# Hybrid delta-rule and gated-recurrence block with output projection and feed-forward

A Trainium2 kernel in Tile, and a series of changes to it. Each change is traced through the code, then its result is given.

The kernel loads a transposed input and streams weight tiles through `wpool`, splitting each weight into a rounded `hi` and a remainder `lo` so that float32r matmuls keep nearly full precision. `project` and `project_tokens` accumulate over 16 contraction blocks in PSUM, while `squares` and `row_scales` build the row normalisation that is applied afterwards. Head routines mix the projections on TensorE, VectorE, ScalarE and GpSimd, and the output projection and feed-forward follow in new PSUM pools. Each tag shares a fixed number of slots; the scheduler orders reads, writes and slot reuse from the recorded accesses of each tile.

## The inputs

The reference program's inputs, by name, type and shape:

~~~text
x: float32 [1, 256, 2048]
w_in: float32 [1, 2048, 8208]
conv_w: float32 [1, 4, 3072]
gdn_a_log: float32 [1, 8]
gdn_dt_bias: float32 [1, 8]
gdn_norm_w: float32 [1, 128]
hgrn_lb_logits: float32 [2, 1024]
hgrn_norm_w: float32 [1, 128]
w_out: float32 [1, 2048, 2048]
norm_mix_w: float32 [1, 2048]
norm_ffn_w: float32 [1, 2048]
w_ff1: float32 [1, 2048, 8192]
w_ff2: float32 [1, 8192, 2048]
norm_final_w: float32 [2048]
~~~

## The kernel

This version passes the check below. Parts that the changes do not touch are left out, as marked.

~~~python
from contextlib import ExitStack
import concourse.bass as bass
import concourse.tile as tile
from concourse import mybir
from concourse._compat import with_exitstack
F32 = mybir.dt.float32
F32R = mybir.dt.float32r
AF = mybir.ActivationFunctionType
ALU = mybir.AluOpType
AX = mybir.AxisListType
PSUM = bass.MemoryType.PSUM
DRAM = bass.MemoryType.DRAM
P = 128
T = 256
D = 2048
KT = D // P
DFF = 8192
NH = 8
CH = 64
EPS = 1e-6
NKEEP = 130
LEVELS = (32, 16, 8, 4, 2)
NL = len(LEVELS)
NM = NL + 1
_CONST_COLS = {}
def _constants():
# ... lines 27 to 35 left out
    b = np.arange(32)[None, :]
    for n, m in enumerate(LEVELS[1:] + (1,)):
        hm[:, n if m > 1 else NM - 1] = (a // (2 * m) == b // (2 * m)) & (a % (2 * m) < m) & (b % (2 * m) >= m)
    hm[:, NM - 2] = a == b
    parts = {
# ... lines 41 to 56 left out
    for name, v in parts.items():
        _CONST_COLS[name] = (at, at + v.shape[1])
        at += v.shape[1]
        cols.append(np.asarray(v, np.float32))
    return np.ascontiguousarray(np.concatenate(cols, 1))
RB, UB, MXB = 2, 1, 2
SOLVE_AT, INVERT_AT = 9, 7
@with_exitstack
def hybrid_block(ctx: ExitStack, tc: tile.TileContext, x, xt, w_in, w_ab, params, w_out, w_ff1, w_ff2,
                 norm_final_w, consts, out):
    nc = tc.nc
    PE, ACT, DVE, POOL, SP = nc.tensor, nc.scalar, nc.vector, nc.gpsimd, nc.sync
    def view(ap, off, dims):
        return bass.AP(ap.tensor, ap.offset + off, [list(ap.ap[0])] + [list(d) for d in dims])
    nc.scalar.preload_act_table_set("natural_log_exp_and_others")
    cpool = ctx.enter_context(tc.tile_pool(name="cpool", bufs=1))
    wpool = ctx.enter_context(tc.tile_pool(name="wpool", bufs=3))
    spool = ctx.enter_context(tc.tile_pool(name="spool", bufs=3))
    bpool = ctx.enter_context(tc.tile_pool(name="bpool", bufs=1))
    dpool = ctx.enter_context(tc.tile_pool(name="dpool", bufs=1, space=DRAM))
    yctx = ExitStack()
    hpool = yctx.enter_context(tc.tile_pool(name="hpool", bufs=1))
    ypool = yctx.enter_context(tc.tile_pool(name="ypool", bufs=1))
    NYA = 12
    yTa = ypool.tile([P, NYA, 2 * T], F32R, tag="yT", name="yTa")
    mctx = ExitStack()
    mp = mctx.enter_context(tc.tile_pool(name="mp", bufs=1))
    psM = mctx.enter_context(tc.tile_pool(name="psM", bufs=MXB, space=PSUM))
    psP = mctx.enter_context(tc.tile_pool(name="psP", bufs=2, space=PSUM))
    def wtile():
        return wpool.tile([P, 2048], F32, tag="w", name="w")
    def acc_p(tag):
        return psP.tile([P, 512], F32, tag=tag, name="acc")
    def mx(name):
        return psM.tile([P, 512], F32, tag="mx", name=name)
    def sv(name):
        return psM.tile([P, 512], F32, tag="sv", name=name, bufs=4 - MXB)
    def split(w, n, hi=None, lo=None, pieces=1, eng=DVE):
        if hi is None:
            hi = spool.tile([P, n], F32R, tag="hi", name="hi")
            lo = spool.tile([P, n], F32R, tag="lo", name="lo")
        if pieces == 1:
            ACT.copy(hi, w)
            eng.tensor_tensor(out=lo, in0=w, in1=hi.bitcast(F32), op=ALU.subtract)
        else:
            for i in range(pieces):
                s = slice(i * n // pieces, (i + 1) * n // pieces)
                split(w[:, s], None, hi[:, s], lo[:, s], eng=eng)
        return hi, lo
    big = hpool.tile([P, 2 * D], F32, tag="h", name="big")
    x3 = big.rearrange("p (k t) -> p k t", k=KT)
    cst = cpool.tile([P, NKEEP], F32, tag="cst", name="cst")
    cst_a = mp.tile([P, consts.shape[1] - NKEEP], F32, tag="cst", name="cst_a")
    prm = cpool.tile([P, NPARAM], F32, tag="prm", name="prm")
    w_first = [wtile() for _ in range(2)]
    ACT.dma_start(prm, params)
    def load(eng, dst, src, pieces):
        for a, b in pieces:
            eng.append((dst[:, a:b], src[:, a:b]))
    xs, ws = [], []
    load(xs, x3, xt, [(2 * n, 2 * n + 2) for n in range(8)])
    load(ws, w_first[0], w_in[0], [(512 * n, 512 * n + 512) for n in range(4)])
    load(ws, w_first[1], w_in[1], [(512 * n, 512 * n + 512) for n in range(4)])
    for a, b in zip(xs, ws):
        SP.dma_start(*a)
        SP.dma_start(*b)
    wab = mp.tile([P, KT, 16], F32, tag="Xt", name="wab")
    def C(name):
        a, b = _CONST_COLS[name]
        return cst[:, a:b] if b <= NKEEP else cst_a[:, a - NKEEP:b - NKEEP]
    ident, ones = C("ident"), C("ones")
    eps = C("eps")
    cols, cw = prm[:, 0:50], prm[:, 50:146]
    hp = prm[:, 146:162].rearrange("p (a h) -> p a h", a=2)
    xT = bpool.tile([P, KT, 2 * T], F32R, tag="xT", name="xT")
    rB = cpool.tile([P, T], F32, tag="rB", name="rB")
    junk = mp.tile([P, 1024], F32, tag="big", name="junk")
    sums = mp.tile([P, 1024], F32, tag="u", name="sums")
    def to_T(dst, k, pt, wcol):
        ACT.activation(dst[:, k, 0:T], pt, AF.Copy, scale=wcol)
        DVE.scalar_tensor_tensor(out=dst[:, k, T:2 * T], in0=pt, scalar=wcol,
                                 in1=dst[:, k, 0:T].bitcast(F32), op0=ALU.mult, op1=ALU.subtract)
    warm = mx("warm")
    POOL.memset(sums[:, 0:P], 0.0)
    for _ in range(11):
        PE.matmul(warm[:, 0:P], lhsT=sums[:, 0:P], rhs=sums[:, 0:P], start=True, stop=True)
    for k in range(KT):
        to_T(xT, k, x3[:, k, :], cols[:, k:k + 1])
    ones_r = cpool.tile([P, P], F32R, tag="ones_r", name="ones_r")
    def squares(c, after):
        t = junk if c else sums
        DVE.tensor_copy(t[:, 0:1], after)
        ACT.activation(t, big[:, c * 1024:(c + 1) * 1024], AF.Square)
        if c:
            DVE.tensor_tensor(out=sums, in0=sums, in1=junk, op=ALU.add)
        if c == 3:
            DVE.tensor_copy(ones_r[:, 0:1], after)
            DVE.tensor_copy(ones_r, ones)
    gnw = cpool.tile([P, 4], F32, tag="gnw", name="gnw")
    rcol = gnw[:, 2:4]
    def row_scales():
        for n in (512, 256):
            DVE.tensor_tensor(out=sums[:, 0:n], in0=sums[:, 0:n], in1=sums[:, n:2 * n], op=ALU.add)
        prb = mx("prb")
        PE.matmul(prb[:, 0:T], lhsT=ones, rhs=sums[:, 0:T], start=True, stop=True)
        for hf in range(2):
            PE.matmul(prb[:, T + hf:T + hf + 1], lhsT=sums[:, hf * P:(hf + 1) * P], rhs=ones[:, 0:1],
                      start=True, stop=True)
        ACT.activation(rB, prb[:, 0:T], AF.Ln, bias=eps, scale=1.0 / D)
        ACT.activation(rB, rB, AF.Exp, scale=-0.5)
        ACT.activation(rcol, prb[:, T:T + 2], AF.Ln, bias=eps, scale=1.0 / D)
        ACT.activation(rcol, rcol, AF.Exp, scale=-0.5)
    par = cpool.tile([P, 6, NH], F32, tag="par", name="par")
    lb, oml = par[:, 0, :], par[:, 1, :]
    def sigmoid_parts(u, r, n):
        ACT.activation(u, r, AF.Abs)
        ACT.activation(u, u, AF.Exp, scale=-1.0)
        ACT.activation(u, u, AF.Ln, bias=1.0)
    def parameters():
        l0, l1 = cols[:, 34:42], cols[:, 42:50]
        DVE.tensor_tensor(out=par[:, 2, :], in0=l0, in1=l1, op=ALU.max)
        DVE.tensor_tensor(out=par[:, 3, :], in0=l0, in1=par[:, 2, :], op=ALU.subtract)
        DVE.tensor_tensor(out=par[:, 4, :], in0=l1, in1=par[:, 2, :], op=ALU.subtract)
        ACT.activation(par[:, 3:5, :], par[:, 3:5, :], AF.Exp)
        DVE.tensor_tensor(out=par[:, 5, :], in0=par[:, 3, :], in1=par[:, 4, :], op=ALU.add)
        DVE.reciprocal(par[:, 5, :], par[:, 5, :])
        DVE.tensor_tensor(out=lb, in0=par[:, 3, :], in1=par[:, 5, :], op=ALU.mult)
        DVE.tensor_scalar(oml, lb, -1.0, 1.0, ALU.mult, ALU.add)
        DVE.tensor_scalar(gnw[:, 0:1], cols[:, 32:33], float(P) ** -0.5, None, ALU.mult)
        DVE.tensor_copy(gnw[:, 1:2], cols[:, 33:34])
    gate = cpool.tile([P, 2, 16], F32, tag="gate", name="gate")
    nsc = cpool.tile([P, 6, NH], F32, tag="nsc", name="nsc")
    def gates():
        ab = spool.tile([P, KT, 2, 16], F32R, tag="hi", name="ab")
        split(wab, None, ab[:, :, 0, :], ab[:, :, 1, :])
        pab = mx("pab")
        for k in range(KT):
            PE.matmul(pab[0:32, :], lhsT=ab[:, k].rearrange("p s c -> p (s c)"), rhs=xT[:, k, :],
                      start=(k == 0), stop=(k == KT - 1))
        abt = mp.tile([32, 2 * T], F32, tag="uz", name="abt")
        DVE.tensor_tensor(out=abt.rearrange("p (a t) -> p a t", a=2), in0=pab[0:32, :].rearrange("p (a t) -> p a t", a=2),
                          in1=rB[0:32, :].unsqueeze(1).to_broadcast([32, 2, T]), op=ALU.mult)
        pg = mx("pg")
        for hf in range(2):
# ... lines 201 to 204 left out
        raw = mp.tile([P, 2, 16], F32, tag="raw", name="raw")
        u = mp.tile([P, 2, 16], F32, tag="gu", name="gu")
# ... lines 207 to 211 left out
        ea = mp.tile([P, NH], F32, tag="ea", name="ea")
        ACT.activation(ea, hp[:, 0, :], AF.Exp)
        sp = mp.tile([P, 2, NH], F32, tag="sp", name="sp")
# ... lines 215 to 217 left out
        DVE.scalar_tensor_tensor(out=u[:, :, NH:], in0=raw[:, :, NH:], scalar=0.0, in1=u[:, :, NH:],
                                 op0=ALU.min, op1=ALU.subtract)
        ACT.activation(gate[:, :, NH:], u[:, :, NH:], AF.Exp)
        pn = mx("pn")
        g0, g1 = gate[:, 0, 0:NH], gate[:, 1, 0:NH]
        def red(n, *terms):
            for i, (m, g) in enumerate(terms):
                PE.matmul(pn[:, n * NH:(n + 1) * NH], lhsT=m, rhs=g, start=(i == 0), stop=(i == len(terms) - 1))
        red(0, (C("m0"), g0))
        red(1, (C("m1"), g0))
        red(2, (C("m2"), g0))
        red(3, (C("m2"), g0), (ones[0:CH], gate[0:CH, 1, 0:NH]))
        red(4, (C("m0"), g1))
        red(5, (C("m1"), g1))
        DVE.tensor_copy(nsc.rearrange("p a h -> p (a h)"), pn[:, 0:48])
        pr = mx("pgr")
        for hf in range(2):
            PE.matmul(pr[0:NH, hf * P:(hf + 1) * P], lhsT=gate[:, hf, 0:NH], rhs=C("upper"), start=True, stop=True)
        gr = mp.tile([NH, T], F32, tag="A", name="gr")
        ACT.copy(gr, pr[0:NH, 0:T])
        POOL.dma_start(scr_g, gr)
    tiles = [0]
    held_back = []
    def w_next():
        n = tiles[0]
        tiles[0] += 1
        if n < 2:
            return w_first[n], n
        w = wtile()
        if n == 2:
            for c in range(4):
                SP.dma_start(w[:, c * 512:(c + 1) * 512], w_in[n][:, c * 512:(c + 1) * 512])
        else:
            SP.dma_start(w, w_in[n])
        if n == 3:
            SP.dma_start(cst, consts[:, 0:NKEEP])
            SP.dma_start(cst_a, consts[:, NKEEP:])
            SP.dma_start(wab, w_ab)
        return w, n
    def halves_of(w, n):
        for q in range(2):
            hi, lo = split(w[:, q * 1024:(q + 1) * 1024], 1024, pieces=2 if n < 3 else 1)
            if n in (2, 3):
                squares(2 * (n - 2) + q, lo[:, 0:1].bitcast(F32))
            yield q, hi, lo
    def project(dsts, eng, bank):
        ng = len(dsts)
        accs = [bank() for _ in range(ng)]
        for kh in range(ng):
            w, n = w_next()
            for q, hi, lo in halves_of(w, n):
                hi = hi.rearrange("p (k g c) -> p k g c", g=ng, c=P)
                lo = lo.rearrange("p (k g c) -> p k g c", g=ng, c=P)
                for kk in range(8 // ng):
                    k = (2 * kh + q) * (8 // ng) + kk
                    for g in range(ng):
                        PE.matmul(accs[g], lhsT=hi[:, kk, g, :], rhs=xT[:, k, :], start=(k == 0), stop=False)
                        PE.matmul(accs[g][:, T:], lhsT=lo[:, kk, g, :], rhs=xT[:, k, 0:T],
                                  start=False, stop=(k == KT - 1))
        for g in range(ng):
            lot = mp.tile([P, T], F32, tag="lot", name="lot", bufs=2)
            ACT.copy(lot, accs[g][:, T:])
            if n < 3:
                DVE.tensor_tensor(out=dsts[g], in0=accs[g][:, 0:T], in1=lot, op=ALU.add)
                held_back.append(dsts[g])
            else:
                DVE.tensor_tensor(out=lot, in0=accs[g][:, 0:T], in1=lot, op=ALU.add)
                eng.tensor_tensor(out=dsts[g], in0=lot, in1=rB, op=ALU.mult)
    tok = [None]
    def project_tokens(c):
        if c == 0:
            tok[0] = [acc_p("tok") for _ in range(2)]
        accs = tok[0]
        w, n = w_next()
        for q, hi, lo in halves_of(w, n):
            for kk in range(2):
                k = c * 4 + q * 2 + kk
                cs = slice(kk * 512, (kk + 1) * 512)
                for hf in range(2):
                    for a, ww in ((0, hi), (T, hi), (0, lo)):
                        PE.matmul(accs[hf], lhsT=xT[:, k, a + hf * P:a + hf * P + P], rhs=ww[:, cs],
                                  start=(k == 0 and a == 0 and ww is hi), stop=(k == KT - 1 and ww is lo))
        if n == 3:
            row_scales()
            for dst in held_back:
                POOL.tensor_tensor(out=dst, in0=dst, in1=rB, op=ALU.mult)
    def tokens_out(dst):
        for hf in range(2):
            ACT.activation(dst[:, hf, :], tok[0][hf], AF.Copy, scale=rcol[:, hf:hf + 1])
    def silu(Z):
        u = mp.tile([P, 512], F32, tag="uz", name="uz")
        if len(Z.shape) == 3:
            u = u.rearrange("p (a c) -> p a c", a=2)
        sigmoid_parts(u, Z, 512)
        DVE.scalar_tensor_tensor(out=u, in0=Z, scalar=0.0, in1=u, op0=ALU.min, op1=ALU.subtract)
        ACT.activation(u, u, AF.Exp)
        DVE.tensor_tensor(out=Z, in0=Z, in1=u, op=ALU.mult)
    PA0 = big[:, 0:5 * 768].rearrange("p (n a t) -> p n a t", n=5, a=2)
    PA1 = mp.tile([P, 3, 2, 384], F32, tag="PA1", name="PA1")
    def PA(hd):
        return PA0[:, hd] if hd < 5 else PA1[:, hd - 5]
    V = mp.tile([P, NH, 2, P], F32, tag="V", name="V")
    SZ = mp.tile([P, 2, 2, 512], F32, tag="SZ", name="SZ")
    scr_g = dpool.tile([NH, T], F32, tag="scr_g", name="scr_g")
    scr_a = dpool.tile([NH, 2, 4, 32, 32], F32, tag="scr_a", name="scr_a")
    HB = 16
    scr_x = dpool.tile([NH * 8, 2, HB * HB], F32, tag="scr_x", name="scr_x")
    def gdn_project(hd):
        pre = mp.tile([P, 4, T], F32, tag="gx", name="pre").rearrange("p a t -> p (a t)")[:, 0:3 * (T + 3)]
        pre = pre.rearrange("p (a t) -> p a t", a=3)
        POOL.memset(pre[:, :, 0:3], 0.0)
        project((pre[:, 0, 3:], pre[:, 1, 3:]), POOL, lambda: acc_p("acc"))
        project((pre[:, 2, 3:],), POOL, lambda: sv("accv"))
        project_tokens(hd % 4)
        if hd % 4 == 3:
            tokens_out(SZ[:, hd // 4])
            for hf in range(2):
                silu(SZ[:, hd // 4, hf])
        return pre
    def gdn_mix(hd, pre):
        R = mp.tile([P, 3, T], F32, tag="R", name="R", bufs=RB)
        for i in range(3):
            def wc(j):
                n = j * 24 + i * 8 + hd
                return cw[:, n:n + 1]
            ACT.activation(R[:, i, :], pre[:, i, 3:], AF.Copy, scale=wc(3))
            for j in range(3):
                DVE.scalar_tensor_tensor(out=R[:, i, :], in0=pre[:, i, j:j + T], scalar=wc(j), in1=R[:, i, :],
                                         op0=ALU.mult, op1=ALU.add)
        u = mp.tile([P, 3, T], F32, tag="u", name="u", bufs=UB)
        sigmoid_parts(u, R, 3 * T)
        DVE.scalar_tensor_tensor(out=u, in0=R, scalar=0.0, in1=u, op0=ALU.min, op1=ALU.subtract)
        ACT.activation(u, u, AF.Exp)
        DVE.tensor_tensor(out=R, in0=R, in1=u, op=ALU.mult)
        pv = mx("pv")
        for hf in range(2):
            PE.transpose(pv[:, hf * P:(hf + 1) * P], R[:, 2, hf * P:(hf + 1) * P], ident)
        ACT.copy(V[:, hd].rearrange("p f e -> p (f e)"), pv[:, 0:T])
        shi = mp.tile([P, 2 * T], F32R, tag="Xn", name="shi")
        slo = mp.tile([P, 2 * T], F32R, tag="Yd", name="slo")
        ACT.activation(shi, R[:, 0:2, :].rearrange("p a t -> p (a t)"), AF.Square)
        DVE.tensor_tensor(out=u[:, 0:2, :], in0=R[:, 0:2, :], in1=R[:, 0:2, :], op=ALU.mult)
        POOL.tensor_tensor(out=slo, in0=u[:, 0:2, :].rearrange("p a t -> p (a t)"), in1=shi.bitcast(F32), op=ALU.subtract)
        pss = mx("pss")
        PE.matmul(pss, lhsT=ones_r, rhs=shi, start=True, stop=False)
        PE.matmul(pss, lhsT=ones_r, rhs=slo, start=False, stop=True)
        ri = u[:, 0:2, :].rearrange("p a t -> p (a t)")
        ACT.activation(ri, pss, AF.Ln, bias=eps)
# ... lines 366 to 368 left out
        big2 = mp.tile([P, 1024], F32, tag="big", name="dt")
        dt, pg = big2[:, 0:384], big2[:, 512:512 + T]
        POOL.dma_start(pg, scr_g[hd:hd + 1, :].to_broadcast([P, T]))
        DVE.tensor_tensor(out=dt[:, 0:T].rearrange("p (a t) -> p a t", t=CH),
                          in0=pg[:, 0:T].rearrange("p (a t) -> p a t", t=CH),
# ... lines 374 to 390 left out
        for b in range(4):
            POOL.dma_start(scr_a[hd, :, b].rearrange("t s c -> s t c"),
                          view(PA(hd)[32 * b:32 * b + 32, 1, :], 32 * b, [[256, 2], [1, 32]]))
    yTb = {}
    def yT(k, a, b):
        return yTa[:, k, a:b] if k < NYA else yTb[0][:, k - NYA, a:b]
    def finish_heads(h0, nh, po, sz, group, scale, bank):
        if h0 >= NYA and not yTb:
            yTb[0] = ypool.tile([P, 2 * NH - NYA, 2 * T], F32R, tag="yb", name="yTb")
        ss = mp.tile([P, 2, nh], F32, tag=f"ss{nh}", name="ss")
        sq = mp.tile([P, P], F32, tag=f"fsq{nh}", name="fsq")
        at = [(hf, n, slice(n * P, (n + 1) * P)) for hf in range(2) for n in range(nh)]
        for hf, n, c in at:
            ACT.activation(sq, po[:, hf, c], AF.Square, accum_out=ss[:, hf, n:n + 1])
# ... lines 405 to 410 left out
        for hf, n, c in at:
            PE.transpose(pt[:, n * T + hf * P:n * T + hf * P + P], sz[:, hf, c], ident)
        src, hs = (yTa, h0) if h0 < NYA else (yTb[0], h0 - NYA)
        pt = pt.rearrange("p (a t) -> p a t", a=nh)
        hi, lo = src[:, hs:hs + nh, 0:T], src[:, hs:hs + nh, T:]
        ACT.activation(hi, pt, AF.Copy, scale=gnw[:, group:group + 1])
        DVE.scalar_tensor_tensor(out=lo, in0=pt, scalar=gnw[:, group:group + 1], in1=hi.bitcast(F32), op0=ALU.mult,
                                 op1=ALU.subtract)
    NB = 2 * NH
    def gdn_invert():
        X = mp.tile([P, HB, HB], F32, tag="X", name="X")
        for n in range(2):
            POOL.dma_start(X[64 * n:64 * n + 64], bass.AP(scr_a.tensor, scr_a.offset + n * HB * 33,
                                                          [[1024, 64], [32, HB], [1, HB]]))
        tmp = mp.tile([P, 64], F32, tag="Xt", name="Xt")
        POOL.affine_select(out=X, in_=X, compare_op=ALU.is_gt, fill=0.0, base=0, pattern=[[-1, HB], [1, HB]],
                           channel_multiplier=0)
        POOL.memset(view(X[:, 0, 0:1], 0, [[HB + 1, HB]]), 1.0)
        for j in range(HB - 1):
            nr, ncol = HB - 1 - j, j + 1
            t3 = tmp[:, 0:nr * ncol].rearrange("p (i m) -> p i m", i=nr)
            POOL.tensor_tensor(out=t3, in0=X[:, j, j + 1:].unsqueeze(2).to_broadcast([P, nr, ncol]),
                               in1=X[:, j, 0:ncol].unsqueeze(1).to_broadcast([P, nr, ncol]), op=ALU.mult)
            POOL.tensor_tensor(out=X[:, j + 1:, 0:ncol], in0=X[:, j + 1:, 0:ncol], in1=t3, op=ALU.subtract)
        POOL.affine_select(out=X, in_=X, compare_op=ALU.is_ge, fill=0.0, base=0, pattern=[[1, HB], [-1, HB]],
                           channel_multiplier=0)
        for n in range(2):
            POOL.dma_start(scr_x[:, n], X[64 * n:64 * n + 64].rearrange("p i m -> p (i m)"))
        Xq = mp.tile([P, NB, HB], F32, tag="Xt", name="Xq")
        for n in range(2):
            POOL.dma_start(Xq[64 * n:64 * n + 64], bass.AP(scr_x.tensor, scr_x.offset + n * 64 * HB,
                                                           [[HB, 64], [8 * HB * HB, NB], [1, HB]]))
        return Xq
    def gdn_solve(Xq):
        Xn = mp.tile([P, NB, 32], F32, tag="Xn", name="Xn")
        Yd = mp.tile([P, NB, 32], F32, tag="Yd", name="Yd")
        for n in range(2):
            DVE.tensor_scalar(Xn[:, :, n * HB:(n + 1) * HB], Xq, C("half")[:, n:n + 1], None, ALU.mult)
        DVE.transpose(Yd.rearrange("p a m -> p (a m)"), Xn.rearrange("p a m -> p (a m)"))
        pQ = sv("pQ")
        pq = [pQ[:, 256 * n:256 * n + 256].rearrange("p (i m) -> p i m", m=HB) for n in range(2)]
        Q4 = [slice(32 * b, 32 * b + 32) for b in range(4)]
        for i in range(NB):
            for b, r in enumerate(Q4):
                PE.matmul(pq[0][r, i, :], lhsT=PA(i // 2)[r, 1, i % 2 * T + 32 * b:i % 2 * T + 32 * b + 32],
                          rhs=Xn[r, i, 0:HB], start=True, stop=True, tile_position=(32 * b, 32 * b))
        Pm = mp.tile([P, NB, HB], F32, tag="Xt", name="Pm")
        ACT.activation(Pm, pq[0], AF.Copy, scale=C("half")[:, 2:3])
        for i in range(NB):
            for b, r in enumerate(Q4):
                PE.matmul(pq[1][r, i, :], lhsT=Yd[r, i, :], rhs=Pm[r, i, :], start=True, stop=True,
                          tile_position=(32 * b, 32 * b))
        DVE.tensor_tensor(out=Xn[:, :, 0:HB], in0=pq[1], in1=Xn[:, :, 0:HB], op=ALU.add)
        DVE.transpose(Yd.rearrange("p a m -> p (a m)"), Xn.rearrange("p a m -> p (a m)"))
        Y = ypool.tile([P, NB, P], F32, tag="yb", name="Y")
        XP = mp.tile([P, NB, 64], F32, tag="X", name="XP")
        X6, P6 = XP[0:64], XP
        POOL.memset(Y, 0.0)
        POOL.memset(X6, 0.0)
        for b in range(4):
            DVE.tensor_copy(Y[32 * b:32 * b + 32, :, 32 * b:32 * b + 32], Yd[32 * b:32 * b + 32])
        for b in range(2):
            DVE.tensor_copy(X6[32 * b:32 * b + 32, :, 32 * b:32 * b + 32], Xn[32 * b:32 * b + 32])
        def amat(i, rows, c):
            hd, t = divmod(i, 2)
            return PA(hd)[rows, 1, t * T + c.start:t * T + c.stop]
        pP, pX = sv("pP"), sv("pX")
        Pn = Xn
        LH = [(64 * u, 64 * u + 32, slice(64 * u, 64 * u + 32), slice(64 * u + 32, 64 * u + 64)) for u in range(2)]
# ... lines 480 to 491 left out
        for i in range(NB):
            PE.matmul(pX[32:64, 32 * i:32 * i + 32], lhsT=Yd[32:64, i, :], rhs=Pn[32:64, i, :],
                      start=True, stop=True, tile_position=(32, 32))
        ACT.copy(X6[32:64, :, 0:32], pX[32:64, :].rearrange("p (a m) -> p a m", m=32))
        for half in range(2):
            pp = sv("pp")
            hs = slice(8 * half, 8 * half + 8)
            for n in range(8):
                i = 8 * half + n
                PE.matmul(pp[64:128, 64 * n:64 * n + 64], lhsT=amat(i, slice(0, 64), slice(64, 128)), rhs=X6[:, i, :],
                          start=True, stop=True, tile_position=(0, 64))
            ACT.activation(P6[64:128, hs].rearrange("p a m -> p (a m)"), pp[64:128, :], AF.Copy, scale=-1.0)
# ... lines 504 to 508 left out
        for q in range(NH // 4):
            hs = slice(4 * q, 4 * q + 4)
            pw = sv("pw0")
            for n in range(4):
                hd = 4 * q + n
                PE.matmul(pw[:, n * P:(n + 1) * P], lhsT=Y[:, 2 * hd, :], rhs=V[:, hd, 0, :], start=True, stop=True)
            ACT.copy(V[:, hs, 0, :], pw.rearrange("p (a e) -> p a e", a=4))
            pr = sv("pr")
            for n in range(4):
                hd = 4 * q + n
                PE.matmul(pr[:, n * P:(n + 1) * P], lhsT=PA(hd)[:, 1, P:T], rhs=V[:, hd, 0, :], start=True, stop=True)
            DVE.tensor_tensor(out=V[:, hs, 1, :], in0=V[:, hs, 1, :], in1=pr.rearrange("p (a e) -> p a e", a=4),
                              op=ALU.subtract)
            pw = sv("pw1")
            for n in range(4):
                hd = 4 * q + n
                PE.matmul(pw[:, n * P:(n + 1) * P], lhsT=Y[:, 2 * hd + 1, :], rhs=V[:, hd, 1, :], start=True, stop=True)
            ACT.copy(V[:, hs, 1, :], pw.rearrange("p (a e) -> p a e", a=4))
        for pair in range(NH // 2):
            po = sv("po").rearrange("p (f c) -> p f c", f=2)
            for n in range(2):
                hd, c = 2 * pair + n, slice(n * P, (n + 1) * P)
                PE.matmul(po[:, 0, c], lhsT=PA(hd)[:, 0, 0:P], rhs=V[:, hd, 0, :], start=True, stop=True)
                PE.matmul(po[:, 1, c], lhsT=PA(hd)[:, 0, P:T], rhs=V[:, hd, 0, :], start=True, stop=False)
                PE.matmul(po[:, 1, c], lhsT=PA(hd)[:, 0, T:384], rhs=V[:, hd, 1, :], start=False, stop=True)
            finish_heads(2 * pair, 2, po, SZ[:, pair // 2, :, pair % 2 * T:pair % 2 * T + T], 0, 1.0 / P, sv)
    ig = [None]
    def hgrn_project(hd):
        R = mp.tile([P, 3, T], F32, tag="R", name="R", bufs=RB)
        project((R[:, 0, :], R[:, 1, :]), DVE, lambda: acc_p("acc"))
        for c in range(2):
            project_tokens(hd % 2 * 2 + c)
        if hd % 2 == 1:
            ig[0] = mp.tile([P, 2, 512], F32, tag="ig", name="ig", bufs=2)
            tokens_out(ig[0])
            silu(ig[0][:, :, T:])
        return R
    def hgrn_mix(hd, R):
        ivg = igs[hd // 2]
        c0 = hd % 2 * P
        u = mp.tile([P, 3, T], F32, tag="u", name="u", bufs=UB)
# ... lines 550 to 555 left out
        gx = mp.tile([P, 4, T], F32, tag="gx", name="gx")
# ... lines 557 to 562 left out
        BIG = 2.0 ** 63
# ... lines 564 to 570 left out
        E = mp.tile([P, NL + 2, T], F32, tag="big", name="E")
# ... lines 572 to 581 left out
        ec = mp.tile([P, 4], F32, tag="ec", name="ec")
# ... lines 583 to 591 left out
        L = mp.tile([P, 2, 2, CH], F32, tag="L", name="L")
# ... lines 593 to 623 left out
        rd = mp.tile([P, 2, 32], F32, tag="rd", name="rd")
        DVE.tensor_reduce(out=rd, in_=md.rearrange("p t n c -> p t c n"), op=ALU.add, axis=AX.X)
        A = mp.tile([P, 384], F32, tag="A", name="A")
# ... lines 627 to 659 left out
    psA = ctx.enter_context(tc.tile_pool(name="psA", bufs=4, space=PSUM))
    psB = ctx.enter_context(tc.tile_pool(name="psB", bufs=4, space=PSUM))
    def acc_a():
        return psA.tile([P, 512], F32, tag="acc", name="acc")
    def acc_b():
        return psB.tile([P, 512], F32, tag="accb", name="accb")
    wp2 = ctx.enter_context(tc.tile_pool(name="wp2", bufs=2, side="right"))
    tq = ctx.enter_context(tc.tile_pool(name="tq", bufs=1, side="right"))
    t1 = ExitStack()
    tp = t1.enter_context(tc.tile_pool(name="tp", bufs=1, side="right"))
    pairs = [0]
    def split_pair(w):
        n = pairs[0] = pairs[0] + 1
        pool, t = (spool, "") if n % 5 < 3 else (wp2, "2")
        return split(w, None, *[pool.tile([P, 1024], F32R, tag=p + t, name=p + t) for p in ("hi", "lo")])
    KP = KT // 2
    SUMS = ((2, 4, 6), (1, 2, 4, 6))
    WITH_SUMS = (2, 1, 4, 6)
    sets = bpool.tile([P, 8192], F32R, tag="xT", name="sets")
    sets2 = tp.tile([P, 3 * 1792], F32R, tag="s2", name="sets2")
    plain = [kp for kp in range(KP) if kp not in SUMS[0]]
    def a_plain(kp):
        n = plain.index(kp)
        return sets[:, n * 1024:(n + 1) * 1024].rearrange("p (k s) -> p k s", k=2)
    def a_sums(kp):
        n = WITH_SUMS.index(kp)
        t, at = (sets2, (n - 1) * 1792) if n else (sets, 6144)
        return t[:, at:at + 1792].rearrange("p (s n t) -> p s n t", s=2, n=7)
    h = hpool.tile([P, 2 * D], F32, tag="h", name="h").rearrange("p (f c) -> p f c", f=2)
    scr_h = dpool.tile([2, P, D], F32, tag="scr_h", name="scr_h")
# ... lines 690 to 692 left out
    op = octx.enter_context(tc.tile_pool(name="op", bufs=1))
    sqj = op.tile([P, 1024], F32, tag="sqj", name="sqj")
    fs = cpool.tile([P, 16], F32, tag="fs", name="fs")
    fills = []
    def fill(n=1):
        for _ in range(n):
            if fills:
                fills.pop(0)()
    def blocks(kp, acc):
# ... lines 702 to 712 left out
        X = op.tile([P, 8, P], F32, tag="X", name="X", bufs=2)
# ... lines 714 to 749 left out
    NF = DFF // P
    NG = NF // 2
    NGR = 8
    gt = []
    def g(kp):
        return gt[kp // (NG // 2)][:, kp % (NG // 2)]
    AT = ((1, 0), (2, 3))
    def product(dst, a, b, start, stop):
        (ah, al), (bh, bl) = a, b
        PE.matmul(dst, lhsT=ah, rhs=bh, start=start, stop=False)
        PE.matmul(dst, lhsT=al, rhs=bh, start=False, stop=False)
        PE.matmul(dst, lhsT=ah, rhs=bl, start=False, stop=stop)
    def halves(hl):
        return [[t[:, c * 512:(c + 1) * 512] for t in hl] for c in range(2)]
    def turn(ng, n, src, acc):
        half, hf = n // 2, n % 2
        pt = acc()
        for c in range(4):
            PE.transpose(pt[:, c * P:(c + 1) * P], src[:, c * P:(c + 1) * P], ident)
        kp = 4 * ng + 2 * half
        ACT.activation(view(g(kp), (0 if hf else P), [[4 * P, 2], [3 * P if hf else P, 2], [1, P]]),
                       pt.rearrange("p (a k t) -> p a k t", a=2, k=2), AF.Square)
    def plain_quad(E, A, B, first, last, n_fill=0, last3=False):
        def one(n, kk):
            hf, c = divmod(n, 2)
            product(E[n], A(kk, hf), B[kk][c], first and kk == 0, (last or last3 and n == 3) and kk == 1)
        for n, kk in [(n, kk) for n in range(4) for kk in range(2)] if last else \
                [(n, kk) for kk in range(2) for n in range(4)]:
            one(n, kk)
            if (n, kk) == (3, 0):
                fill(n_fill)
    def plain_weights(w):
        B12, B11 = halves(split_pair(w[:, 0:1024]))
        B21, B22 = halves(split_pair(w[:, 1024:2048]))
        return (B11, B12), (B21, B22)
    def sum_quad(E, M, A, w, a0, z0):
        TT = tq.tile([P, 2048], F32, tag="TT", name="TT")
        B = [w[:, c * 512:(c + 1) * 512] for c in range(4)]
# ... lines 788 to 795 left out
        B11 = [tq.tile([P, 512], F32R, tag=t, name=t) for t in ("hi4", "lo4")]
# ... lines 797 to 802 left out
    def joins(M):
        p1, p5, p6, p7 = M
        C4 = cp.tile([P, 4, 512], F32, tag="C", name="C4")
        ACT.copy(C4[:, 0], p1)
        DVE.tensor_tensor(out=C4[:, 1], in0=p6, in1=C4[:, 0], op=ALU.add)
        DVE.tensor_tensor(out=C4[:, 2], in0=p5, in1=C4[:, 1], op=ALU.add)
        DVE.tensor_tensor(out=C4[:, 3], in0=p7, in1=C4[:, 2], op=ALU.add)
        DVE.tensor_tensor(out=C4[:, 1], in0=p7, in1=C4[:, 1], op=ALU.add)
        return C4
    c1 = ExitStack()
    for ng in range(NGR):
        bank_e, bank_m = (acc_a, acc_b) if ng % 2 == 0 else (acc_b, acc_a)
        E = [bank_e() for _ in range(4)]
        M = None
        with_sums = SUMS[ng % 2]
        for kp in range(KP):
            w = wtile()
            SP.dma_start(w, w_ff1[ng * KP + kp])
            if kp not in with_sums:
# ... lines 822 to 826 left out
                if ng == 0 and kp == 1:
# ... lines 828 to 834 left out
                    fp = ctx.enter_context(tc.tile_pool(name="fp", bufs=1))
                    gt += [fp.tile([P, NG // 2, 4 * P], F32, tag=f"g{i}", name=f"g{i}") for i in range(2)]
                    cp = c1.enter_context(tc.tile_pool(name="cp", bufs=1))
                continue
            if M is None:
                M = [bank_m() for _ in range(4)]
# ... lines 841 to 850 left out
    f2 = ctx.enter_context(tc.tile_pool(name="f2", bufs=1, side="right"))
    tail = bpool.tile([P, 8192], F32, tag="xT", name="tail")
# ... lines 853 to 856 left out
    fin = cpool.tile([P, 12], F32, tag="fin", name="fin")
    sqf = f2.tile([P, 512], F32, tag="sqf", name="sqf")
    o = [o0, None]
    NP = 5
    DVE.memset(fin, 0.0)
    def weighted(hf, a, b):
        DVE.scalar_tensor_tensor(out=o[hf][:, a:b], in0=h[:, hf, a:b], scalar=float(D) ** 0.5, in1=nfw[:, a:b],
                                 op0=ALU.mult, op1=ALU.mult)
    def piece(hf, n, a, b, acc, with_o=True):
        hv = h[:, hf, a:b]
        DVE.scalar_tensor_tensor(out=hv, in0=acc, scalar=fs[:, 6 + hf:7 + hf], in1=hv, op0=ALU.mult, op1=ALU.add)
        ACT.activation(sqf[:, 0:b - a], hv, AF.Square, accum_out=fin[:, hf * NP + n:hf * NP + n + 1])
        if with_o:
            weighted(hf, a, b)
    def row_rstd(hf, n, last):
        s = fin[:, 2 * NP + hf:2 * NP + hf + 1]
        DVE.tensor_reduce(out=s, in_=fin[:, hf * NP:hf * NP + n], op=ALU.add, axis=AX.X)
        DVE.tensor_scalar(s, s, D * EPS, None, ALU.add)
        def go():
            r = fin[:, hf * NP + last:hf * NP + last + 1]
            DVE.tensor_tensor(out=r, in0=r, in1=s, op=ALU.add)
            POOL.tensor_tensor(out=r, in0=r, in1=C("nhalf"), op=ALU.pow)
            return r
        return go
    def scaled(hf, eng, a, b, s):
        if eng is ACT:
            ACT.activation(h[:, hf, a:b], o[hf][:, a:b], AF.Copy, scale=s)
        else:
            DVE.tensor_scalar(h[:, hf, a:b], o[hf][:, a:b], s, None, ALU.mult)
        (ACT if eng is ACT else SP).dma_start(out[0, hf * P:(hf + 1) * P, a:b], h[:, hf, a:b])
    SUMS2 = (3, 7, 10, 14, 17, 21, 24, 28)
    TAIL = 2
    KP2 = NF // 2
    def a2_plain(kp):
        gs = f2.tile([P, 2, 4, P], F32R, tag="gs", name="gs", bufs=3)
        split(g(kp).rearrange("p (n t) -> p n t", n=4), None, gs[:, 0], gs[:, 1])
        return lambda kk, hf: (gs[:, 0, AT[kk][hf]], gs[:, 1, AT[kk][hf]])
    def a2_sums(kp):
        X, S = g(kp).rearrange("p (n t) -> p n t", n=4), f2.tile([P, 4, P], F32, tag="S", name="S")
        DVE.tensor_tensor(out=S[:, 0], in0=X[:, 0], in1=X[:, 3], op=ALU.add)
        DVE.tensor_tensor(out=S[:, 1], in0=S[:, 0], in1=X[:, 1], op=ALU.subtract)
        DVE.tensor_tensor(out=S[:, 2], in0=X[:, 1], in1=X[:, 0], op=ALU.subtract)
        DVE.tensor_tensor(out=S[:, 3], in0=X[:, 2], in1=S[:, 1], op=ALU.subtract)
        st = f2.tile([P, 2, 7, P], F32R, tag="st", name="st")
        split(X[:, 1:4], None, st[:, 0, 0:3], st[:, 1, 0:3])
        split(S, None, st[:, 0, 3:7], st[:, 1, 3:7])
        return [(st[:, 0, n], st[:, 1, n]) for n in range(7)]
    def add_to_h(hf, a, part):
        hv = h[:, hf, a:a + 512]
        DVE.scalar_tensor_tensor(out=hv, in0=part, scalar=fs[:, 6 + hf:7 + hf], in1=hv, op0=ALU.mult, op1=ALU.add)
    for q in range(2):
        bank_e, bank_m = bank_m, bank_e
        E = [bank_e() for _ in range(4)]
        M = None
        held = []
        for kp in range(KP2):
            w = wtile()
            SP.dma_start(w, w_ff2[q * KP2 + kp])
            if kp in SUMS2:
                if M is None:
                    M = [bank_m() for _ in range(4)]
                sum_quad(E, M, a2_sums(kp), w, kp == SUMS2[0], kp == SUMS2[-1])
                if kp == SUMS2[-1]:
# ... lines 920 to 922 left out
                    if q == 1:
                        c1.close()
                        o[1] = ctx.enter_context(tc.tile_pool(name="op2", bufs=1)).tile([P, D], F32, tag="o1", name="o1")
                        weighted(1, 0, 1024)
                continue
            A, B = a2_plain(kp), plain_weights(w)
# ... lines 929 to 934 left out
        def finish(n, c0=0, cols=512, bank=None):
            hf, c = divmod(n, 2)
            for kp, A, B in held:
                for kk in range(2):
                    bh, bl = B[kk][c]
                    if bank is None:
                        product(E[n], A(kk, hf), (bh, bl), False, kp == KP2 - 1 and kk == 1)
                    else:
                        product(bank, A(kk, hf), (bh[:, c0:c0 + cols], bl[:, c0:c0 + cols]),
                                kp == KP2 - TAIL and kk == 0, kp == KP2 - 1 and kk == 1)
# ... lines 945 to 969 left out
NPARAM = 162
def _laid_out(i):
    import numpy as np
    w = i["w_in"][0]
    def pair(a, b):
        return np.stack([w[:, c:c + P].reshape(2, 8, P, P) for c in (a, b)], 3).transpose(0, 2, 1, 3, 4).reshape(2, P, 2048)
    def tokens(v):
        return v.reshape(4, 4, P, 512).transpose(0, 2, 1, 3).reshape(4, P, 2048)
    G, H = NH * P, NH * P * 4 + 16
# ... lines 979 to 989 left out
    def columns(a):
        return a.reshape(-1, P).T
# ... lines 992 to 1007 left out
def kernel(**inputs):
# ... lines 1009 to 1015 left out
    for name, a in _laid_out({n: _np.asarray(v) for n, v in inputs.items()}).items():
        a = _np.ascontiguousarray(a)
        arrays[f"in_{name}_dram"] = a
        args.append(nc.dram_tensor(f"in_{name}_dram", a.shape, _mybir.dt.from_np(a.dtype), kind="ExternalInput").ap())
    args.append(nc.dram_tensor("out_0_dram", (1, T, D), F32, kind="ExternalOutput").ap())
# ... lines 1021 to 1025 left out
~~~

## The check

Each version is built for the chip and then run in the instruction-level simulator with its race detector on. The run must end, and the outputs must be finite and agree with the reference within bounds. A version can fail by a data race (a PSUM bank conflict among them), a semaphore race, a deadlock, NaN or inf, wrong values, a read of memory that it has not written, or a refusal by the build. The simulator fills memory that was never written with NaN and refuses most reads of bytes that still belong to an earlier tile. Tile gives a tile its slot at its first write; tiles of one tag take their slots in the order in which the code first writes them, while other ready work may be reordered; a deadlock over slots is found when the kernel is built.

## Change 1, to the kernel above

~~~diff
--- before.py
+++ after.py
@@ -108,8 +108,8 @@
     cst = cpool.tile([P, NKEEP], F32, tag="cst", name="cst")
     cst_a = mp.tile([P, consts.shape[1] - NKEEP], F32, tag="cst", name="cst_a")
     prm = cpool.tile([P, NPARAM], F32, tag="prm", name="prm")
-    w_first = [wtile() for _ in range(2)]
-    ACT.dma_start(prm, params)
+    w_first = [wtile() for _ in range(3)]
+    ACT.dma_start(prm[:, 0:KT], params[:, 0:KT])
     def load(eng, dst, src, pieces):
         for a, b in pieces:
             eng.append((dst[:, a:b], src[:, a:b]))
~~~

The change makes `w_first` a list of three `wtile()` tiles instead of two, and narrows the opening load of `params` to the first `KT` columns of `prm`. Two things are to be checked: whether every column of `prm` that `cols`, `cw` and `hp` hand to a reader has been written, and whether the third tile of `w_first` leaves the slots of tag `w` in `wpool` available to later tiles.

`prm` has `NPARAM = 162` columns. `cols, cw = prm[:, 0:50], prm[:, 50:146]` and `hp = prm[:, 146:162]` hand out all of them. The replaced line `ACT.dma_start(prm, params)` filled all 162; the new one fills `0:KT`, and `KT = D // P` is 16. The block `if n == 3:` in `w_next` loads `cst`, `cst_a` and `wab`, not `prm`.

The `to_T` loop reads `cols[:, k:k + 1]` for k from 0 to 15, and those are written. `parameters` reads `cols[:, 32:33]` and `cols[:, 34:42]`, `gates` reads `hp[:, 0, :]` from column 146 on, and `gdn_mix` takes `wc(3)` of head 0 at `cw` column 72, which is `prm` column 122. These lie in the 146 columns that lost their load, so whichever reader comes first reads memory that was never written.

`wpool` has three slots. `w_next` returns `w_first[n]` only under `if n < 2:` and calls `wtile()` for n equal to 2, and the two `load(ws, ...)` lines fill `w_first[0]` and `w_first[1]`. A slot is taken at the first write, so the unwritten third tile holds none. The version fails on `prm`.

Verdict: it reads memory that it has not written, or goes out of bounds.

Result: the version read memory that it had not written, or went out of bounds.

~~~text
RuntimeError: Attempt to read data for sbuf tensor prm_89 (id: 10) accessed memory that's uninitialized
~~~

## Change 2, to the kernel above

~~~diff
--- before.py
+++ after.py
@@ -241,15 +241,10 @@
     def w_next():
         n = tiles[0]
         tiles[0] += 1
-        if n < 2:
-            return w_first[n], n
         w = wtile()
-        if n == 2:
-            for c in range(4):
-                SP.dma_start(w[:, c * 512:(c + 1) * 512], w_in[n][:, c * 512:(c + 1) * 512])
-        else:
-            SP.dma_start(w, w_in[n])
+        SP.dma_start(w, w_in[n])
         if n == 3:
+            SP.dma_start(prm[:, KT:], params[:, KT:])
             SP.dma_start(cst, consts[:, 0:NKEEP])
             SP.dma_start(cst_a, consts[:, NKEEP:])
             SP.dma_start(wab, w_ab)
~~~

The change makes `w_next` allocate and load a fresh tile for every `n`, without the `w_first` branch, and adds a load of `prm[:, KT:]` at `n == 3`. Two things are to be checked: whether the slots of the `w_first` tiles come back to `wpool` for the later `wtile()` calls, and whether the second write of `prm[:, KT:]` is ordered against its first load and all readers.

`wpool` has `bufs=3`. The loop over `zip(xs, ws)` still writes `w_first[0]` and `w_first[1]`, four loads each, and the removed `return w_first[n], n` was what passed them to `split`. A tile's release depends on its accessors, here four loads that wait on no later work. The tile for n equal to 0 takes the third slot; the next two take the slots of `w_first[0]` and `w_first[1]` once those loads have landed. Each new tile is filled from `w_in[n]` before `split` reads it, so no circle forms and the operands are the same.

`ACT.dma_start(prm, params)` writes all 162 columns; `SP.dma_start(prm[:, KT:], params[:, KT:])` rewrites columns 16 to 161. The Trainium skill, in "DMA: Bandwidth & Descriptors", says that only the full completion count orders two DMAs. Both accesses are to one tracked tile, so the scheduler puts that wait between the writes, and waits against overlapping readers too. The second write copies the same source columns, so a reader on either side gets equal values. The `to_T` loop reads only columns 0 to 15.

Verdict: it passes the check.

Result: the version passed the check.

## Change 3, to the kernel above

~~~diff
--- before.py
+++ after.py
@@ -256,10 +256,18 @@
         return w, n
     def halves_of(w, n):
         for q in range(2):
-            hi, lo = split(w[:, q * 1024:(q + 1) * 1024], 1024, pieces=2 if n < 3 else 1)
-            if n in (2, 3):
-                squares(2 * (n - 2) + q, lo[:, 0:1].bitcast(F32))
+            hi, lo = split(w[:, q * 1024:(q + 1) * 1024], 1024)
+            if n == 3:
+                squares(2 + q, lo[:, 0:1].bitcast(F32))
             yield q, hi, lo
+    def pair_of(acc, hi, lo, k):
+        PE.matmul(acc, lhsT=hi, rhs=xT[:, k, :], start=(k == 0), stop=False)
+        PE.matmul(acc[:, T:], lhsT=lo, rhs=xT[:, k, 0:T], start=False, stop=(k == KT - 1))
+    def join(acc, dst):
+        lot = mp.tile([P, T], F32, tag="lot", name="lot", bufs=2)
+        ACT.copy(lot, acc[:, T:])
+        DVE.tensor_tensor(out=dst if dst is not None else lot, in0=acc[:, 0:T], in1=lot, op=ALU.add)
+        return lot
     def project(dsts, eng, bank):
         ng = len(dsts)
         accs = [bank() for _ in range(ng)]
~~~

The change makes `halves_of` split each half in one piece and call `squares` only at `n == 3`, and defines the helpers `pair_of` and `join`. Two things are to be checked: whether `hi` and `lo` from the undivided `split` hold what the matmuls of `project` read, and whether all of `sums` holds the first two quarters' squares before `squares(2, ...)` adds to it.

`halves_of` passes 1024 columns to `split` with the default `pieces=1`. That allocates `hi` and `lo` of 1024 columns, `ACT.copy(hi, w)` fills one and the subtraction fills the other. `project` views them as `(k g c)`, which is 4 by 2 by 128 for two outputs and 8 by 1 by 128 for one. Every slice that the matmuls read is therefore written; the two pieces of 512 covered the same columns. `pair_of` and `join` are only defined.

`squares(c, after)` writes its square to `t = junk if c else sums`, so all 1024 columns of `sums` are filled without being read first only when c is 0. The old condition `if n in (2, 3):` gave c the values 0, 1, 2 and 3. The new call `squares(2 + q, ...)` gives 2 and 3.

Before it, `POOL.memset(sums[:, 0:P], 0.0)` wrote 128 columns for the warming matmuls. At c equal to 2, `DVE.tensor_tensor(out=sums, in0=sums, in1=junk, op=ALU.add)` reads all 1024, of which 896 were never written. The sum would also lack the squares of `big[:, 0:2048]`, but this read comes first and stops the version.

Verdict: it reads memory that it has not written, or goes out of bounds.

Result: the version read memory that it had not written, or went out of bounds.

~~~text
RuntimeError: Attempt to read data for sbuf tensor sums_113 (id: 17) accessed memory that's partially uninitialized
~~~

## Change 4, on top of change 2

This one passes the check and is taken as given; later changes start from it.

~~~diff
--- before.py
+++ after.py
@@ -91,25 +91,20 @@
         return psM.tile([P, 512], F32, tag="mx", name=name)
     def sv(name):
         return psM.tile([P, 512], F32, tag="sv", name=name, bufs=4 - MXB)
-    def split(w, n, hi=None, lo=None, pieces=1, eng=DVE):
+    def split(w, n, hi=None, lo=None, eng=DVE):
         if hi is None:
             hi = spool.tile([P, n], F32R, tag="hi", name="hi")
             lo = spool.tile([P, n], F32R, tag="lo", name="lo")
-        if pieces == 1:
-            ACT.copy(hi, w)
-            eng.tensor_tensor(out=lo, in0=w, in1=hi.bitcast(F32), op=ALU.subtract)
-        else:
-            for i in range(pieces):
-                s = slice(i * n // pieces, (i + 1) * n // pieces)
-                split(w[:, s], None, hi[:, s], lo[:, s], eng=eng)
+        ACT.copy(hi, w)
+        eng.tensor_tensor(out=lo, in0=w, in1=hi.bitcast(F32), op=ALU.subtract)
         return hi, lo
     big = hpool.tile([P, 2 * D], F32, tag="h", name="big")
     x3 = big.rearrange("p (k t) -> p k t", k=KT)
     cst = cpool.tile([P, NKEEP], F32, tag="cst", name="cst")
     cst_a = mp.tile([P, consts.shape[1] - NKEEP], F32, tag="cst", name="cst_a")
     prm = cpool.tile([P, NPARAM], F32, tag="prm", name="prm")
-    w_first = [wtile() for _ in range(2)]
-    ACT.dma_start(prm, params)
+    w_first = [wtile() for _ in range(3)]
+    ACT.dma_start(prm[:, 0:KT], params[:, 0:KT])
     def load(eng, dst, src, pieces):
         for a, b in pieces:
             eng.append((dst[:, a:b], src[:, a:b]))
@@ -117,9 +112,14 @@
     load(xs, x3, xt, [(2 * n, 2 * n + 2) for n in range(8)])
     load(ws, w_first[0], w_in[0], [(512 * n, 512 * n + 512) for n in range(4)])
     load(ws, w_first[1], w_in[1], [(512 * n, 512 * n + 512) for n in range(4)])
-    for a, b in zip(xs, ws):
+    V_AFTER = (0, 1, 3, 5, 7)
+    vs = []
+    load(vs, w_first[2], w_in[2], [(0, 256), (256, 512)] + [(512 * n, 512 * n + 512) for n in range(1, 4)])
+    for n, (a, b) in enumerate(zip(xs, ws)):
         SP.dma_start(*a)
         SP.dma_start(*b)
+        if n in V_AFTER:
+            SP.dma_start(*vs[V_AFTER.index(n)])
     wab = mp.tile([P, KT, 16], F32, tag="Xt", name="wab")
     def C(name):
         a, b = _CONST_COLS[name]
@@ -251,10 +251,18 @@
         return w, n
     def halves_of(w, n):
         for q in range(2):
-            hi, lo = split(w[:, q * 1024:(q + 1) * 1024], 1024, pieces=2 if n < 3 else 1)
-            if n in (2, 3):
-                squares(2 * (n - 2) + q, lo[:, 0:1].bitcast(F32))
+            hi, lo = split(w[:, q * 1024:(q + 1) * 1024], 1024)
+            if n == 3:
+                squares(2 + q, lo[:, 0:1].bitcast(F32))
             yield q, hi, lo
+    def pair_of(acc, hi, lo, k):
+        PE.matmul(acc, lhsT=hi, rhs=xT[:, k, :], start=(k == 0), stop=False)
+        PE.matmul(acc[:, T:], lhsT=lo, rhs=xT[:, k, 0:T], start=False, stop=(k == KT - 1))
+    def join(acc, dst):
+        lot = mp.tile([P, T], F32, tag="lot", name="lot", bufs=2)
+        ACT.copy(lot, acc[:, T:])
+        DVE.tensor_tensor(out=dst if dst is not None else lot, in0=acc[:, 0:T], in1=lot, op=ALU.add)
+        return lot
     def project(dsts, eng, bank):
         ng = len(dsts)
         accs = [bank() for _ in range(ng)]
@@ -264,20 +272,34 @@
                 hi = hi.rearrange("p (k g c) -> p k g c", g=ng, c=P)
                 lo = lo.rearrange("p (k g c) -> p k g c", g=ng, c=P)
                 for kk in range(8 // ng):
-                    k = (2 * kh + q) * (8 // ng) + kk
                     for g in range(ng):
-                        PE.matmul(accs[g], lhsT=hi[:, kk, g, :], rhs=xT[:, k, :], start=(k == 0), stop=False)
-                        PE.matmul(accs[g][:, T:], lhsT=lo[:, kk, g, :], rhs=xT[:, k, 0:T],
-                                  start=False, stop=(k == KT - 1))
+                        pair_of(accs[g], hi[:, kk, g, :], lo[:, kk, g, :], (2 * kh + q) * (8 // ng) + kk)
         for g in range(ng):
-            lot = mp.tile([P, T], F32, tag="lot", name="lot", bufs=2)
-            ACT.copy(lot, accs[g][:, T:])
-            if n < 3:
-                DVE.tensor_tensor(out=dsts[g], in0=accs[g][:, 0:T], in1=lot, op=ALU.add)
-                held_back.append(dsts[g])
-            else:
-                DVE.tensor_tensor(out=lot, in0=accs[g][:, 0:T], in1=lot, op=ALU.add)
-                eng.tensor_tensor(out=dsts[g], in0=lot, in1=rB, op=ALU.mult)
+            eng.tensor_tensor(out=dsts[g], in0=join(accs[g], None), in1=rB, op=ALU.mult)
+    def project_first(dsts):
+        tiles[0] = 3
+        accs = [acc_p("acc"), acc_p("acc"), sv("accv")]
+        ops = {}
+        def piece(t, a, b):
+            if a % 1024 == 0:
+                ops[t] = [spool.tile([P, 1024], F32R, tag=h, name=h) for h in ("hi", "lo")]
+            c = slice(a % 1024, a % 1024 + b - a)
+            hi, lo = split(w_first[t][:, a:b], None, ops[t][0][:, c], ops[t][1][:, c])
+            return hi.rearrange("p (k c) -> p k c", c=P), lo.rearrange("p (k c) -> p k c", c=P)
+        for n in range(8):
+            hi, lo = piece(n // 4, n % 4 * 512, n % 4 * 512 + 512)
+            for i in range(4):
+                pair_of(accs[i % 2], hi[:, i], lo[:, i], 2 * n + i // 2)
+            if n in V_AFTER:
+                k0 = 2 * n if n < 2 else 2 * n - 2
+                hi, lo = piece(2, k0 * P, (2 * n + 2) * P)
+                for i in range(2 * n + 2 - k0):
+                    pair_of(accs[2], hi[:, i], lo[:, i], k0 + i)
+                if n >= 5:
+                    squares((n - 5) // 2, lo[:, 0, 0:1].bitcast(F32))
+        for acc, dst in zip(accs, dsts):
+            join(acc, dst)
+            held_back.append(dst)
     tok = [None]
     def project_tokens(c):
         if c == 0:
@@ -321,8 +343,11 @@
         pre = mp.tile([P, 4, T], F32, tag="gx", name="pre").rearrange("p a t -> p (a t)")[:, 0:3 * (T + 3)]
         pre = pre.rearrange("p (a t) -> p a t", a=3)
         POOL.memset(pre[:, :, 0:3], 0.0)
-        project((pre[:, 0, 3:], pre[:, 1, 3:]), POOL, lambda: acc_p("acc"))
-        project((pre[:, 2, 3:],), POOL, lambda: sv("accv"))
+        if hd == 0:
+            project_first([pre[:, i, 3:] for i in range(3)])
+        else:
+            project((pre[:, 0, 3:], pre[:, 1, 3:]), POOL, lambda: acc_p("acc"))
+            project((pre[:, 2, 3:],), POOL, lambda: sv("accv"))
         project_tokens(hd % 4)
         if hd % 4 == 3:
             tokens_out(SZ[:, hd // 4])
~~~

## Change 5, on top of change 4

~~~diff
--- before.py
+++ after.py
@@ -81,8 +81,8 @@
     yTa = ypool.tile([P, NYA, 2 * T], F32R, tag="yT", name="yTa")
     mctx = ExitStack()
     mp = mctx.enter_context(tc.tile_pool(name="mp", bufs=1))
+    psP = mctx.enter_context(tc.tile_pool(name="psP", bufs=2, space=PSUM))
     psM = mctx.enter_context(tc.tile_pool(name="psM", bufs=MXB, space=PSUM))
-    psP = mctx.enter_context(tc.tile_pool(name="psP", bufs=2, space=PSUM))
     def wtile():
         return wpool.tile([P, 2048], F32, tag="w", name="w")
     def acc_p(tag):
@@ -112,14 +112,13 @@
     load(xs, x3, xt, [(2 * n, 2 * n + 2) for n in range(8)])
     load(ws, w_first[0], w_in[0], [(512 * n, 512 * n + 512) for n in range(4)])
     load(ws, w_first[1], w_in[1], [(512 * n, 512 * n + 512) for n in range(4)])
-    V_AFTER = (0, 1, 3, 5, 7)
     vs = []
-    load(vs, w_first[2], w_in[2], [(0, 256), (256, 512)] + [(512 * n, 512 * n + 512) for n in range(1, 4)])
+    load(vs, w_first[2], w_in[2], [(512 * n, 512 * n + 512) for n in range(4)])
     for n, (a, b) in enumerate(zip(xs, ws)):
         SP.dma_start(*a)
         SP.dma_start(*b)
-        if n in V_AFTER:
-            SP.dma_start(*vs[V_AFTER.index(n)])
+        if n % 2 == 1:
+            SP.dma_start(*vs[n // 2])
     wab = mp.tile([P, KT, 16], F32, tag="Xt", name="wab")
     def C(name):
         a, b = _CONST_COLS[name]
@@ -280,21 +279,20 @@
         tiles[0] = 3
         accs = [acc_p("acc"), acc_p("acc"), sv("accv")]
         ops = {}
-        def piece(t, a, b):
-            if a % 1024 == 0:
+        def piece(t, n, pieces):
+            if n % 2 == 0:
                 ops[t] = [spool.tile([P, 1024], F32R, tag=h, name=h) for h in ("hi", "lo")]
-            c = slice(a % 1024, a % 1024 + b - a)
-            hi, lo = split(w_first[t][:, a:b], None, ops[t][0][:, c], ops[t][1][:, c])
+            c = slice(n % 2 * 512, n % 2 * 512 + 512)
+            hi, lo = split(w_first[t][:, n % 4 * 512:n % 4 * 512 + 512], None, ops[t][0][:, c], ops[t][1][:, c])
             return hi.rearrange("p (k c) -> p k c", c=P), lo.rearrange("p (k c) -> p k c", c=P)
         for n in range(8):
-            hi, lo = piece(n // 4, n % 4 * 512, n % 4 * 512 + 512)
+            hi, lo = piece(n // 4, n, 8)
             for i in range(4):
                 pair_of(accs[i % 2], hi[:, i], lo[:, i], 2 * n + i // 2)
-            if n in V_AFTER:
-                k0 = 2 * n if n < 2 else 2 * n - 2
-                hi, lo = piece(2, k0 * P, (2 * n + 2) * P)
-                for i in range(2 * n + 2 - k0):
-                    pair_of(accs[2], hi[:, i], lo[:, i], k0 + i)
+            if n % 2 == 1:
+                hi, lo = piece(2, n // 2, 4)
+                for i in range(4):
+                    pair_of(accs[2], hi[:, i], lo[:, i], n // 2 * 4 + i)
                 if n >= 5:
                     squares((n - 5) // 2, lo[:, 0, 0:1].bitcast(F32))
         for acc, dst in zip(accs, dsts):
~~~

The change opens `psP` before `psM`, and loads and multiplies `w_first[2]` in four equal pieces after odd `n`, in place of the five set by `V_AFTER`. Two things are to be checked: whether the four pieces give `accs[2]` each `k` once with its matching slice of `xT`, and whether each PSUM bank is free of earlier accesses when `psA` or `psB` reuses it.

After odd n, `piece(2, n // 2, 4)` receives 0, 1, 2 and 3, and splits columns 0, 512, 1024 and 1536 onward of `w_first[2]`, 512 at a time. `SP.dma_start(*vs[n // 2])` loads the same four ranges. Each piece is four blocks of 128, and `n // 2 * 4 + i` numbers them 0 to 3, 4 to 7, 8 to 11 and 12 to 15. So `accs[2]` gets each k once, with `start` at 0 and `stop` at 15, against `xT[:, k, :]`.

The six operand pairs are first written at n equal to 0, 1, 2, 4, 5 and 6. The fourth, fifth and sixth need the slots of pairs last read at n equal to 1, 3 and 3, so three slots suffice.

`psM` holds two `mx` and two `sv` tiles, `psP` two `acc` and two `tok`. Each is 2 KiB, so they fill the 8 banks in either order. `psA` and `psB` need eight again, hence banks of finished pools. A release depends on all accessors of its tile, and the next tenant's first write waits for it. Swapping the pools changes bank numbers, not that wait.

Verdict: it passes the check.

Result: the version passed the check.
